# A change to a kernel

A Trainium2 kernel in raw Bass. Each change is traced through the code before it is run; then its result is given, and at the end why.

## The inputs

From the reference program:

~~~python
D_MODEL = 2048
BATCH = 1
SEQ = 256
DEPTH = 1
HEAD_DIM = 128
N_HEADS = D_MODEL // HEAD_DIM
N_FOX_HEADS = N_HEADS // 2
N_NSA_HEADS = N_HEADS - N_FOX_HEADS
NSA_GROUP = 4
NSA_KV_HEADS = N_NSA_HEADS // NSA_GROUP
D_MIX = (N_FOX_HEADS + N_NSA_HEADS) * HEAD_DIM
CMP_BLOCK = 32
CMP_STRIDE = 16
SLC_BLOCK = 64
SLC_TOPK = 16
WINDOW = 512
Q_BLOCK = 128
D_FF = -(-8 * D_MODEL // (3 * 256)) * 256
RMS_EPS = 1e-6
NEG_INF = -1e30
FORCE_SCORE = 1e9
FOX_W = N_FOX_HEADS * HEAD_DIM
NSA_W = N_NSA_HEADS * HEAD_DIM
KV_W = NSA_KV_HEADS * HEAD_DIM
IN_SPLITS = (FOX_W, FOX_W, FOX_W, N_FOX_HEADS, NSA_W, KV_W, KV_W, KV_W, KV_W, KV_W, KV_W, 3 * N_NSA_HEADS)
IN_WIDTH = sum(IN_SPLITS)
N_ATTN_HEADS = 8
ATTN_WIDTH = N_ATTN_HEADS * HEAD_DIM
N_CONV_GROUPS = 8
CONV_CH = N_CONV_GROUPS * HEAD_DIM
MIX_WIDTH = ATTN_WIDTH + CONV_CH
IN_COLS = 3 * ATTN_WIDTH + 2 * CONV_CH
CONV_K = 31
MOBA_BLOCK = 256
MOBA_TOPK = 3
Q_CHUNK = 128
N_MOD = 6
LN_EPS = 1e-5
NEG_INF_2 = -1e30
def setup_inputs(seed=0):
    out = dict(first_inputs(seed))
    for name, value in second_inputs(seed + 1).items():
        if name != "x":
            out[name + "_2"] = value
    return out
def setup_inputs(seed=0):
    import zlib
    import numpy as np
    out = dict(_drawn_inputs(seed))
    spreads = {}
    factors = {'attn_norm': 4.545,
     'fox_q_norm': 8.0,
     'fox_k_norm': 8.0,
     'nsa_q_norm': 8.0,
     'cmp_k_norm': 8.0,
     'slc_k_norm': 8.0,
     'win_k_norm': 8.0,
     'cmp_pos_k': 28.553,
     'cmp_pos_v': 7.786,
     'ffn_norm': 3.858,
     'mix_pre_g_2': 8.0,
     'mix_post_g_2': 181.127,
     'conv_b_2': 57.04,
     'conv_ln_g_2': 171.843,
     'conv_ln_b_2': 179.377,
     'ffn_pre_g_2': 182.105,
     'ffn_post_g_2': 200.0}
    for name, (base, spread) in spreads.items():
        noise = np.random.default_rng([zlib.crc32(name.encode()), seed]).standard_normal(out[name].shape)
        drawn = base * np.exp(spread * noise) if base else spread * noise
        out[name] = __import__('jax').numpy.asarray(drawn.astype(out[name].dtype))
    for name, factor in factors.items():
        out[name] = (out[name] * factor).astype(out[name].dtype)
    return out
~~~

## The kernel

This version passes the check below. Parts that the changes do not touch are left out, as marked.

~~~python
def build_two_blocks(nc, io, out):
    import concourse.bass as bass
    from concourse import mybir
    from contextlib import ExitStack
    F32, F32R = mybir.dt.float32, mybir.dt.float32r
    ACT = mybir.ActivationFunctionType
    ALU = mybir.AluOpType
    AX = mybir.AxisListType
    P = 128
    T, D = io["x"].shape[1], io["x"].shape[2]
    TT = T // P
    KD = D // P
# ... lines 13 to 17 left out
    CW = 512
    HPC = CW // HD
    KPU = 2
    NU = KD // KPU
    RAW_SLOTS, SPLIT_SLOTS = 4, 4
    SCALE = HD ** -0.5
    CMP_STRIDE, CMP_BLOCK = 16, io["cmp_pos_k"].shape[1]
    N_CMP = T // CMP_STRIDE - 1
    CONV_K, CONV_CH = io["conv_w_2"].shape[1], io["conv_w_2"].shape[2]
    CONV_G = CONV_CH // P
    BIG = 1e30
    TAB = T + P
    def wview(name):
        return io[name][0].rearrange("(k p) n -> p k n", p=P)
    W = {n: wview(n) for n in ("w_in", "w_out", "w_gate", "w_up", "w_down",
                               "w_in_2", "w_out_2", "w_gate_2", "w_up_2", "w_down_2", "ada_w_2")}
    def at(base, r, stride):
        return base if r is None else r * stride + base
    pos = {"C": 0, "U": 0, "R": 0, "A": 0}
    pending = []
    def chunk(w, n0, st, prev=None, k0=0, nu=NU, n_step=0, ada=None, **more):
        c = dict(w=w, n0=n0, n_step=n_step, st=st, prev=prev, k0=k0, nu=nu, C=pos["C"], U=pos["U"],
                 R=pos["R"], ada=None, keep=pending.pop() if pending else None, **more)
        if ada is not None and ada["half"] == 1:
            pending.append(dict(kind=ada["kind"], dst=ada["dst"], blk=ada["blk"]))
        if ada is not None:
            c["ada"] = dict(ada, A=pos["A"])
            pos["A"] += 4
        pos["C"] += 1
        pos["U"] += nu
        pos["R"] += nu
        return c
    o_ff = 3 * FOX_H * HD
    o_qn = o_ff + FOX_H
    o_kv = o_qn + NSA_H * HD
    o_gt = o_kv + 6 * NSA_G * HD
    N_SMALL = FOX_H + 3 * NSA_H
    IN1 = [(0, ("normed", "fq", 0)), (CW, ("normed", "fq", 4)), (2 * CW, ("normed", "fk", 0)),
           (3 * CW, ("normed", "fk", 4)), (4 * CW, ("value", "fv", 0)),
           (o_qn, ("normed", "nq", 0)), (o_qn + CW, ("normed", "nq", 4)), (o_kv, ("plain", "kcvc", 0)),
           (o_kv + CW, ("kv", "ks", 0)), (o_kv + 2 * CW, ("kv", "kw", 0)),
           (5 * CW, ("value", "fv", 4))]
    S_IN1 = []
    prev = None
    for n0, cons in IN1:
        S_IN1.append(chunk("w_in", n0, "act", prev))
        prev = cons
    LAST1 = prev
    SMALL_OUT = 5
    assert IN1[SMALL_OUT - 1][1][0] == "value"
    R_CMP = pos["R"]
    N_CMPU = 2 * 4
    ADA_AT = (1, 2, 5, 6)
    ADA_LATE = (4, 5, 6, 7)
    EARLY = 3
    pos["R"] += N_CMPU
    U_CMP = pos["U"]
    ada_blk = [0]
    def ada_pair(kind, col, dst, step=0, n=1):
        b = ada_blk[0]
        ada_blk[0] += n
        return [dict(kind=kind, col=col, dst=dst, blk=b, half=h, step=step) for h in range(2)]
    def out_pairs(w, dst, prev, ada, first):
        got = []
        for p in range(2):
            a = ada[p] or [None, None]
            for h in range(2):
                n = 2 * p + h
                got.append(chunk(w, n * CW, "mid", prev, ada=a[h], first=first if n == 0 else None))
                prev = ("add", dst, n, *(("sum", 1) if dst == "x" else ("gated_copy", 3)))
        return got, prev
    S_OUT1, prev = out_pairs("w_out", "x", None,
                             [ada_pair("row", 4 * CW * 2, 0), ada_pair("row", 4 * CW * 2 + CW, CW)], "mix1")
    LAST_OUT1 = prev
    KEEP_OUT1 = pending.pop()
    def ffn(tag, dst, ada_list, f):
        steps, prev, pair0 = [], None, f * (FF // CW)
        groups = [4, 4, 3]
        assert sum(groups) * CW == FF
        done = 0
        al = list(ada_list)
# ... lines 99 to 105 stand in the diff
                    assert all(blocks[q + 1][1] - blocks[q][1] == st and blocks[q + 1][0] == blocks[q][0]
                               for q in range(trips - 1))
                    a = ada_pair(blocks[0][0], blocks[0][1], blocks[0][2], st, trips)
                col = (done + j) * CW
                q = pair0 + done + j
                a1 = chunk("w_gate" + tag, col, "act", prev, n_step=CW, ada=a[0])
                a2 = chunk("w_up" + tag, col, "act", ("gate", q), n_step=CW, ada=a[1])
                if trips > 1:
                    for k, m in (("C", 2), ("U", 2 * NU), ("R", 2 * NU)):
                        pos[k] += m * (trips - 1)
                    if a[0]:
                        pos["A"] += 8 * (trips - 1)
                        pending[0]["blk"] += trips - 1
                        pending[0]["dst"] += (trips - 1) * (4 if a[0]["kind"] == "col" else CW)
                    else:
                        assert a1["keep"] is None
                return [a1, a2], ("up", q, 4 * j)
            body, nxt = pair(0, 1, prev)
            steps += body
# ... lines 125 to 131 stand in the diff
                    body, _ = pair(j, trips, nxt)
                    steps.append(dict(loop=trips, body=body))
                else:
                    body, _ = pair(j, 1, nxt)
                    steps += body
                j += trips
                nxt = ("up", pair0 + done + j - 1, 4 * (j - 1))
            prev = nxt
            kc = 4 * n
            for p in range(2):
                a = [None, None]
                if al:
                    k_, c_, d_ = al.pop(0)
                    a = ada_pair(k_, c_, d_)
                for h in range(2):
                    m = 2 * p + h
                    steps.append(chunk("w_down" + tag, m * CW, "mid", prev, k0=4 * done, nu=kc // KPU, ada=a[h],
                                       pairs=pair0 + done + n, first="ffn" if m == 0 else None))
                    how = ("copy" if dst == "y" and g == 0 else "part", None)
                    if g == len(groups) - 1:
                        how = ("sum", 2) if dst == "x" else ("gated_sum", 5)
                    prev = ("add", dst, m, *how)
            done += n
# ... lines 155 to 161 stand in the diff
           (0, ("plain", "mq", 0)), (CW, ("plain", "mq", 4)), (2 * CW, ("plain", "mk", 0)),
           (3 * CW, ("plain", "mk", 4)), (4 * CW, ("value", "mv", 0)), (5 * CW, ("value", "mv", 4))]
    S_IN2 = []
    prev = None
    CONV_POOL = [1, 2, 3]
    CONV_DVE = [g for g in range(CONV_G) if g not in CONV_POOL]
    CONV_A, CONV_B = 3, 5
    CONV_CUT = 128
    early = [(k, g) for k in range(CONV_K) for g in CONV_DVE + CONV_POOL[-1:] if g < 4]
    late = [(k, g) for k in range(CONV_K) for g in CONV_DVE if g >= 4]
    for i, (n0, cons) in enumerate(IN2):
        cv = []
        if CONV_A <= i < CONV_B:
            per = -(-len(early) // (CONV_B - CONV_A))
            cv = early[(i - CONV_A) * per:(i - CONV_A + 1) * per]
        if i >= CONV_B:
            per = -(-len(late) // (len(IN2) - CONV_B))
            cv = late[(i - CONV_B) * per:(i - CONV_B + 1) * per]
# ... lines 180 to 188 stand in the diff
    TURNS = [c for _, c in IN1 if c[0] != "value"] + [c for _, c in IN2 if c[0] not in ("value", "keep_a")]
    NORMED = [c for _, c in IN1 if c[0] in ("normed", "kv")]
    consumer_of = {}
    def note(steps, last):
        for s in steps:
            for trip in range(s.get("loop", 1)):
                for c in s.get("body", [s]):
                    p = c["prev"]
                    C = c["C"] + 2 * trip
                    if p:
                        consumer_of[C - 1] = (p[0], p[1] + trip) if p[0] in ("gate", "up") else p
        consumer_of[C] = last
    note(S_IN1, LAST1)
    note(S_OUT1, LAST_OUT1)
    note(S_FFN1, LAST_FFN1)
    note(S_IN2, LAST2)
    note(S_OUT2, LAST_OUT2)
    note(S_FFN2, LAST_FFN2)
    READ, n_free = {}, [0, 0]
    for C in range(len(consumer_of)):
        p = consumer_of[C]
        if p[0] in ("gate", "up", "glu"):
            READ[C] = (p[0], 2 * p[1] + 2)
        else:
            n_free[C % 2] += 1
            READ[C] = (("free", C % 2), n_free[C % 2])
    JOBS = []
    for h in range(FOX_H):
        JOBS.append(dict(q="fq", k="fk", v="fv", h=h, kv=h, o=h, chunk=h, first=True, last=True, gate=None,
                         table="mask", decay=True, cmp=False))
    for h in range(NSA_H):
        for b, (k, vv) in enumerate((("ks", "vs"), ("kw", "vw"))):
            JOBS.append(dict(q="nq", k=k, v=vv, h=h, kv=h // HPG, o=FOX_H + h, chunk=FOX_H + h, first=b == 0,
                             last=b == 1, gate=3 * h + 1 + b, table="alibi", decay=False, cmp=b == 1))
    N_JOB1, N_OUT_1 = len(JOBS), FOX_H + NSA_H
    for h in range(8):
        JOBS.append(dict(q="mq", k="mk", v="mv", h=h, kv=h, o=N_OUT_1 + h, chunk=h, first=True, last=True,
                         gate=None, table="mask2", decay=False, cmp=False))
    top = ExitStack()
    with top:
        def sb(name, shape, dt=F32, scope=None, side=None):
            kw = {"side": side} if side else {}
            return (scope or top).enter_context(nc.sbuf_tensor(name, shape, dt, **kw))
        def sem(name):
            return top.enter_context(nc.semaphore(name))
        x_res = sb("x_res", [P, TT, D])
        mid_hi = sb("mid_hi", [P, KD, T], F32R)
        mid_lo = sb("mid_lo", [P, KD, T], F32R)
        raw = sb("raw", [P, RAW_SLOTS, KPU, CW])
        w_hi = sb("w_hi", [P, SPLIT_SLOTS, KPU, CW], F32R)
        w_lo = sb("w_lo", [P, SPLIT_SLOTS, KPU, CW], F32R)
        ysb = sb("ysb", [P, TT, CW])
        zsb = sb("zsb", [P, TT, CW])
        ident = sb("ident", [P, P])
        ones = sb("ones", [P, P])
        consts = sb("consts", [P, 4])
        cols = sb("cols", [P, P])
        pos_cols = sb("pos_cols", [P, 2 * CMP_BLOCK])
        conv_w_cols = sb("conv_w_cols", [P, CONV_G, CONV_K + 1])
        q_gain = sb("q_gain", [P, 2])
        norm_scale = sb("norm_scale", [P, 4, KD])
        norm_shift = sb("norm_shift", [P, 4, KD])
        mod_cols = sb("mod_cols", [P, 4 * KD])
        c_act = sb("c_act", [P, KD])
        sq_sum = sb("sq_sum", [P, 6, TT, D // CW])
        mean_sq = sb("mean_sq", [P, 6, TT])
        std = sb("std", [P, 6, TT])
        rstd = sb("rstd", [P, 6, TT])
        head_ss = sb("head_ss", [P, TT * HPC])
        head_std = sb("head_std", [P, TT * HPC])
        head_rstd = sb("head_rstd", [P, TT * HPC])
        ada_bias = sb("ada_bias", [P, CW])
        right = ExitStack()
        act_hi = sb("act_hi", [P, KD, T], F32R, right, "right")
        act_lo = sb("act_lo", [P, KD, T], F32R, right, "right")
        right.close()
        right = ExitStack()
# ... lines 266 to 321 left out
        gate_row1 = sb("gate_row1", [P, D], F32, B)
# ... lines 323 to 338 left out
        y_acc = sb("y_acc", [P, TT, D], F32, Ds)
        gate_row2 = sb("gate_row2", [P, D], F32, Ds)
# ... lines 341 to 356 left out
        ss_act, ms_ready, std_ready, rstd_ready = (sem("ss_act"), sem("ms_ready"), sem("std_ready"),
                                                   sem("rstd_ready"))
# ... lines 359 to 370 left out
        ada_bias_loaded, ada_used, ada_summed, ada_out = (sem("ada_bias_loaded"), sem("ada_used"),
                                                          sem("ada_summed"), sem("ada_out"))
# ... lines 373 to 392 left out
        def wait_read(eng, C, r=None):
            key, value = READ[C]
            eng.wait_ge(READ_SEM[key], at(value, r, 2))
# ... lines 396 to 407 left out
        def keep(eng, prev, t, put, done):
# ... lines 409 to 416 left out
            elif kind == "plain" and prev[1] == "kcvc":
                put(heads["kc"][:, :, cols_t], v(0, 2), 1.0)
                put(heads["vc"][:, :, cols_t], v(2, 4), 1.0).then_inc(done, 1)
            elif kind == "plain":
# ... lines 421 to 427 left out
        def squares(i):
            return i * TT * (D // CW) - (D // CW if i else 0)
# ... lines 430 to 438 left out
        def _(sp):
# ... lines 440 to 470 left out
            def load(c, r):
                for u in range(c["nu"]):
# ... lines 473 to 483 left out
                    ada_at = ADA_LATE if c is S_OUT2[0] else ADA_AT
# ... lines 485 to 488 left out
            run(S_IN1, sp, load)
# ... lines 490 to 502 left out
            def load_out1(c, r):
                if c is c0:
# ... lines 505 to 520 left out
            run(S_FFN1, sp, load)
            run(S_IN2, sp, load)
            run(S_OUT2, sp, load)
# ... lines 524 to 526 left out
            run(S_FFN2, sp, load)
            for t in range(TT):
                for h in range(2):
                    sp.wait_ge(x_updated, 4 * (TT + t) + 2 * h + 2)
                    sp.dma_start(out[0, t * P:(t + 1) * P, h * D // 2:(h + 1) * D // 2],
                                 x_res[:, t, h * D // 2:(h + 1) * D // 2]).then_inc(out_stored, 16)
            sp.wait_ge(out_stored, 16 * 2 * TT)
        @block.gpsimd
        def _(pool):
# ... lines 536 to 574 left out
            for blk in (blk_k, blk_v):
                pads = blk[:, :, :].rearrange("p l (g n) -> p l g n", g=NSA_G)[:, :, :, N_CMP:]
# ... lines 577 to 601 left out
        def _(pe):
# ... lines 603 to 651 left out
            def consume(prev, C, r):
                if prev is None or prev[0] in ("value", "keep_a", "add", "gate"):
# ... lines 654 to 677 left out
            def gemm(c, r, before=lambda u: None, after=lambda u: None):
# ... lines 679 to 681 left out
                for u in range(nu):
# ... lines 683 to 687 left out
                    if c.get("first") == "mix2" and u < NU - CONV_G // KPU:
                        pe.wait_ge(o_lo, N_OUT_1 + KPU * (u + 1))
                    if c.get("first") == "mix2" and u >= NU - CONV_G // KPU:
                        pe.wait_ge(ln_lo, 1 if u < NU - CONV_G // KPU // 2 else 2)
                    if c.get("first") == "ffn":
# ... lines 693 to 709 left out
                    if c is S_IN1[SMALL_OUT] and u == 6:
                        small_fold()
                    if c is S_IN1[SMALL_OUT + 2] and u == 3:
# ... lines 713 to 719 left out
                    if a and a["half"] == 1 and u == 5:
                        pe.wait_ge(ada_used, at(2 * (a["A"] + 4), r, 16))
                        if a["blk"] >= 1:
                            pe.wait_ge(ada_out, at(a["blk"], r, 1))
# ... lines 724 to 741 left out
                            pe.matmul(s[:, c0:c0 + n], decay[:, t * P:(t + 1) * P],
                                      minus_eye[:, h:h + 1].to_broadcast([FOX_H, n]), start=False, stop=False)
                            ins = pe.matmul(s[:, c0:c0 + n], ident[0:FOX_H, h:h + 1].to_broadcast([FOX_H, P]),
                                            decay[:, 0:n], start=False, stop=True)
                    ins.then_inc(scored, 1)
                def turn(j):
                    pe.wait_ge(scaled, 2 * j + 2)
                    if j - j0 >= 2:
                        pe.wait_ge(p_out, j - 1)
                    for c in range(3):
                        ins = pe.transpose(bank[2 + j % 2][:, c * P:(c + 1) * P], prob[:, j % 2, c * P:(c + 1) * P],
                                           ident[:, :])
                    ins.then_inc(p_turned, 1)
                def values(j):
                    b = JOBS[j]
                    o = bank[4 + b["o"] % 2]
                    pe.wait_ge(p_out, j + 1)
                    if b["first"] and j > j0 and b["o"] - JOBS[j0]["o"] >= 2:
                        pe.wait_ge(o_lo, b["o"] - 1)
                    v = vals[b["v"]]
                    pT = probT[:, j % 2, :]
                    pe.matmul(o[:, 0:T], v[:, 0, b["kv"], :], pT[:, 0:T], start=b["first"], stop=False)
                    ins = pe.matmul(o[:, P:T], v[:, 1, b["kv"], :], pT[:, T:TAB], start=False, stop=b["last"] and not b["cmp"])
                    if b["cmp"]:
                        pe.wait_ge(cmp_pT_out, 1)
                        r0 = 32 * (b["h"] % 4)
                        ins = pe.matmul(o[:, 0:T], vcmp[r0:r0 + 32, b["kv"], :],
                                        cmp_probT[r0:r0 + 32, b["h"] // 4, :], start=False, stop=True)
                    ins.then_inc(pv_done, 1)
                for i in range(j0, j1 + 3):
                    if i < j1:
                        scores(i)
                    if j0 + 2 <= i < j1 + 2:
                        turn(i - 2)
                    if i >= j0 + 3:
                        values(i - 3)
                    hook(i)
            first_gemm(S_IN1[0], 0)
            run(S_IN1[1:], pe, gemm)
            consume(LAST1, C_IN1, None)
            wait_read(pe, C_IN1 - 2)
            wait_read(pe, C_IN1 - 1)
            pe.wait_ge(decay_ready, 1)
            pe.wait_ge(turn_out_a, len(IN1) - 2)
            pe.wait_ge(turn_out_d, len(IN1) - 2)
            def compressed(i):
                if i in (-1, 0):
                    kind, blk = i + 1, (blk_k, blk_v)[i + 1]
                    pe.wait_ge(blk_zero, kind + 1)
                    pe.wait_ge(blk_ready, kind + 1)
                    for j in range(4):
                        R = R_CMP + 4 * kind + j
                        pe.wait_ge(raw_loaded[R % RAW_SLOTS], 16 * (R // RAW_SLOTS + 1))
                        w = raw[:, R % RAW_SLOTS].rearrange("p a n -> p (a n)")
                        for l in range(8):
                            ins = pe.matmul(MISC[kind][0:64, 0:HD], blk[:, 8 * j + l, :], w[:, l * HD:(l + 1) * HD],
                                            start=(j + l == 0), stop=(j == 3 and l == 7))
                        ins.then_inc(cmp_used, 1)
                if i == 1:
                    pe.wait_ge(kc_n, 1)
                    pe.transpose(MISC[0][:, T:T + 64], kcn[:, :], ident[0:64, 0:64]).then_inc(kc_turned, 1)
                if i == 3:
                    pe.wait_ge(kc_ready, 1)
                    pe.wait_ge(vc_ready, 1)
                    for h in range(NSA_H):
                        for t in range(TT):
                            g = h // HPG
                            c0 = (t * NSA_H + h) * 32
                            ins = pe.matmul(MISC[1][:, c0:c0 + 32], heads["nq"][:, h, t * P:(t + 1) * P],
                                            kcmpT[:, 32 * g:32 * g + 32], start=True, stop=True)
                    ins.then_inc(cmp_scored, 1)
                if i == 8:
                    pe.wait_ge(cmp_p, 1)
                    for hh in range(2):
                        for t in range(TT):
                            src = cmp_prob[:, t * NSA_H + hh * 4:t * NSA_H + hh * 4 + 4, :].rearrange(
                                "p h n -> p (h n)")
                            ins = pe.transpose(MISC[0][:, (hh * TT + t) * P:(hh * TT + t + 1) * P], src, ident[:, :])
# ... lines 820 to 835 stand in the diff
                if i == N_JOB1 + 2:
                    pe.wait_ge(conv_pool, 1)
                    pe.wait_ge(conv_dve, len(early) + len(late))
                    for g in range(CONV_G):
                        ins = pe.matmul(MISC[0][:, 0:T], ones[:, :], convT[:, g, :], start=(g == 0),
                                        stop=(g == CONV_G - 1))
                    ins.then_inc(ln_sum, 1)
                if i == N_JOB1 + 5:
                    pe.wait_ge(ln_sq, 1)
                    for g in range(CONV_G):
                        ins = pe.matmul(MISC[1][:, 0:T], ones[:, :], conv_sq[:, g, :], start=(g == 0),
                                        stop=(g == CONV_G - 1))
                    ins.then_inc(ln_var, 1)
            attend(N_JOB1, len(JOBS), cost2, prob2, probT2, layer_norm)
            run(S_OUT2, pe, gemm)
            first_gemm(S_FFN2[0], 3)
            run(S_FFN2[1:], pe, gemm)
        @block.scalar
        def _(act):
            chain = [0]
            def link(ins):
                chain[0] += 1
                ins.then_inc(chain_a, 1)
                act.wait_ge(chain_a, chain[0])
            n_sq = [0]
            def square(i, t, q, src):
                act.activation(ysb[:, 0, :], src, ACT.Square, accum_out=sq_sum[:, i, t, q:q + 1]).then_inc(ss_act, 1)
                n_sq[0] += 1
                act.wait_ge(ss_act, n_sq[0])
            def root_table():
                link(act.activation(head_std[:, 0:1], consts[:, 2:3], ACT.Sqrt))
            def root(i):
                act.wait_ge(ms_ready, i + 1)
                act.activation(std[:, i, :], mean_sq[:, i, :], ACT.Sqrt, bias=consts[:, 0:1],
                               scale=1.0 / D).then_inc(std_ready, 1)
            def rows(i, i_stat):
                j = i % NU
                act.wait_ge(rstd_ready, i_stat + 1)
                if i >= 2:
                    act.wait_ge(xn_turned, i - 1)
                act.activation(ysb[:, i % 2, 0:KPU * P], x_res[:, 0, j * KPU * P:(j + 1) * KPU * P], ACT.Copy,
                               scale=rstd[:, i_stat, 0:1]).then_inc(xn_ready_a, 1)
            def first_split(c, n, i_stat):
                def norm_hi(j):
                    i = n * NU + j
                    act.wait_ge(full_ready, i + 1)
                    act.activation(act_hi[:, KPU * j:KPU * j + KPU, :].rearrange("p k t -> p (k t)"),
                                   zsb[:, i % 2, :], ACT.Copy).then_inc(act_hi_done, 1)
                def before(u):
                    if u + 1 < NU:
                        rows(n * NU + u + 1, i_stat)
                    if u >= 1:
                        norm_hi(u - 1)
                    if n == 0 and u == 1:
                        act.wait_ge(small_loaded, 32)
                        act.activation(ws[:, :, 0, :], w_small[:, :, :], ACT.Copy).then_inc(ws_split_hi, 1)
                rows(n * NU, i_stat)
                split(c, None, before)
                norm_hi(NU - 1)
            def pre(prev, C, r):
                if prev is None:
                    return
                A_, free = acc(C - 1), acc_free[(C - 1) % 2]
                kind = prev[0]
                if kind == "gate":
                    q = prev[1]
                    if q >= 1:
                        act.wait_ge(h_ready, at(2 * q, r, 2))
                    for t in range(TT):
                        ins = act.activation(ysb[:, t, :], A_[t][:, :], ACT.Silu).then_inc(sig_ready, 1)
                elif kind == "add" and prev[4] is not None:
                    _, dst, n, how, i = prev
                    for t in range(TT):
                        if how == "gated_copy":
                            square(i, t, n, A_[t][:, :])
                        else:
                            wait_read(act, C - 1)
                            d = x_res if dst == "x" else y_acc
                            square(i, t, n, d[:, t, n * CW:(n + 1) * CW])
                elif kind == "value":
# ... lines 916 to 920 left out
                elif kind == "keep_a":
# ... lines 922 to 927 left out
                elif kind == "glu":
                    for t in range(TT):
                        act.activation(zsb[:, t, :], A_[t][:, :], ACT.Sigmoid).then_inc(glu_sig, 1)
                elif kind == "plain":
# ... lines 932 to 938 left out
                elif kind in ("normed", "kv"):
# ... lines 940 to 952 left out
            def post(prev, C, r):
                if prev is None or prev[0] in ("value", "keep_a", "add", "gate"):
# ... lines 955 to 967 left out
            def split(c, r, before=lambda u: None, units=None):
                for u in units or range(c["nu"]):
# ... lines 970 to 976 left out
                    if u == 3:
                        pre(c["prev"], c["C"], r)
                    if c is S_IN1[SMALL_OUT] and u == 6:
                        act.wait_ge(cols_ready, 2)
                        act.activation(c_act[:, :], cols[:, 64:64 + KD], ACT.Silu).then_inc(c_ready, 1)
                    if c is S_IN1[SMALL_OUT + 1] and u == 6:
# ... lines 983 to 1016 left out
            for q in range(D // CW):
                square(0, 0, q, x_res[:, 0, q * CW:(q + 1) * CW])
            root(0)
            first_split(S_IN1[0], 0, 0)
            run(S_IN1[1:], act, split)
            act.wait_ge(parts_used, LAST_U["in1"])
            pre(LAST1, C_IN1, None)
            post(LAST1, C_IN1, None)
# ... lines 1025 to 1043 left out
            pre(LAST_OUT1, LAST_C["out1"], None)
            root(1)
            first_split(S_FFN1[0], 1, 1)
            run(S_FFN1[1:], act, split)
            root_table()
            pre(LAST_FFN1, LAST_C["ffn1"], None)
            root(2)
            first_split(S_IN2[0], 2, 2)
            run(S_IN2[1:], act, split)
            act.wait_ge(parts_used, LAST_U["in2"])
            pre(LAST2, LAST_C["in2"], None)
            post(LAST2, LAST_C["in2"], None)
            def layer_norm(i):
# ... lines 1057 to 1063 left out
                early_split(S_OUT2[0], i, len(JOBS))
# ... lines 1065 to 1076 left out
            split(S_OUT2[0], None, before=conv_hi, units=range(EARLY, NU))
            run(S_OUT2[1:], act, split)
            root_table()
            act.wait_ge(parts_used, LAST_U["out2"])
            pre(LAST_OUT2, LAST_C["out2"], None)
            root(3)
            for t in range(TT):
                for q in range(D // CW):
# ... lines 1085 to 1087 left out
            first_split(S_FFN2[0], 3, 4)
            run(S_FFN2[1:], act, split)
            root_table()
            pre(LAST_FFN2, LAST_C["ffn2"], None)
            root(5)
        @block.vector
        def _(dve):
# ... lines 1095 to 1144 left out
            def pre(prev, C, r):
                if prev is None:
# ... lines 1147 to 1157 left out
                if kind == "add":
# ... lines 1159 to 1161 left out
                    for t in range(TT):
# ... lines 1163 to 1166 left out
                        elif how == "copy":
# ... lines 1168 to 1193 left out
                elif kind == "glu":
# ... lines 1195 to 1199 left out
            def post(prev, C, r):
                if prev is None or prev[0] in ("value", "keep_a", "add", "gate"):
# ... lines 1202 to 1230 left out
            def ada_step(c, r, i):
# ... lines 1232 to 1234 left out
                for kk in range(KPU):
# ... lines 1236 to 1238 left out
                    if k == 0:
                        if a["blk"] >= 1:
                            dve.wait_ge(ada_summed, at(a["blk"], r, 1))
                        dve.wait_ge(ada_bias_loaded, at(16 * (a["blk"] + 1), r, 16))
# ... lines 1243 to 1247 left out
            def ada_keep(a, r):
                dve.wait_ge(ada_summed, at(a["blk"] + 1, r, 1))
                if a["kind"] == "col":
                    j0 = a["dst"]
                    dve.tensor_copy(mod_cols[:, bass.ds(at(j0, r, 4), 4)], MISC[0][:, 0:4]).then_inc(ada_out, 1)
                else:
                    row = gate_row1 if a["kind"] == "row" else gate_row2
                    o = row[:, bass.ds(at(a["dst"], r, CW), CW)]
                    dve.tensor_tensor(o, MISC[0][:, :], o, ALU.mult).then_inc(ada_out, 1)
            def split(c, r, before=lambda u: None, after=lambda u: None, units=None):
                nu = c["nu"]
                conv = list(c.get("conv", []))
                for u in units or range(nu):
# ... lines 1261 to 1270 left out
                    for _ in range(-(-len(conv) // (nu - u))):
                        conv_step(*conv.pop(0))
                    ada_at = ADA_LATE if c in (S_OUT1[0], S_OUT2[0]) else ADA_AT
                    if c["ada"] and u in ada_at:
                        ada_step(c, r, ada_at.index(u))
                    if u == 2 and c is S_OUT1[2]:
# ... lines 1277 to 1279 left out
                    if c is S_IN1[SMALL_OUT + 1] and u == 3:
# ... lines 1281 to 1283 left out
                    if u == 3:
                        pre(c["prev"], c["C"], r)
                    if c is S_IN1[SMALL_OUT] and u == 3:
# ... lines 1287 to 1289 left out
                    if c is S_IN1[SMALL_OUT + 1] and u == 3:
# ... lines 1291 to 1295 left out
                    if c is S_IN1[SMALL_OUT + 2] and u == 1:
# ... lines 1297 to 1302 left out
                    if c is S_IN1[SMALL_OUT + 2] and u == 6:
# ... lines 1304 to 1313 left out
            def attend(j0, j1, cost, prob, row_min, row_sum, row_inv, hook=lambda i: None):
                for i in range(j0, j1 + 4):
# ... lines 1316 to 1326 left out
                    if j0 < i <= j1:
# ... lines 1328 to 1331 left out
                        if b["gate"] is not None:
# ... lines 1333 to 1343 left out
            def gated_add(i_stat, base):
                for t in range(TT):
                    for q in range(D // CW):
                        cols_q = slice(q * CW, (q + 1) * CW)
                        dve.scalar_tensor_tensor(x_res[:, t, cols_q], y_acc[:, t, cols_q], rstd[:, i_stat, t:t + 1],
                                                 x_res[:, t, cols_q], ALU.mult, ALU.add).then_inc(x_updated, 1)
                dve.wait_ge(x_updated, base + TT * (D // CW))
            dve.wait_ge(x_loaded[1], 16)
            for q in range(D // CW):
                x_q = x_res[:, 1, q * CW:(q + 1) * CW]
                link(dve.tensor_tensor_reduce(zsb[:, 1, :], x_q, x_q, 1.0, 0.0, ALU.mult, ALU.add,
                                              sq_sum[:, 0, 1, q:q + 1]))
            mean_root(0)
            rows(0, 0)
            dve.wait_ge(cols_turned, 1)
            dve.tensor_copy(cols[:, 0:110], MISC[0][:, 0:110]).then_inc(cols_ready, 1)
            dve.tensor_copy(pos_cols[:, :], MISC[0][:, 128:192])
            dve.tensor_copy(conv_w_cols[:, :, 0:CONV_K],
                            MISC[1][:, 0:32 * CONV_G].rearrange("p (g k) -> p g k", k=32)[:, :, 0:CONV_K]).then_inc(
                cols_ready, 1)
            dve.wait_ge(cols_ready, 2)
            dve.tensor_scalar(q_gain[:, 0:1], cols[:, 80:81], -SCALE, None, ALU.mult)
            dve.tensor_scalar(q_gain[:, 1:2], cols[:, 82:83], -SCALE, None, ALU.mult)
            link(dve.tensor_copy(norm_scale[:, 0:2, :].rearrange("p n k -> p (n k)"), cols[:, 0:2 * KD]))
            dve.wait_ge(tables_made, 1)
            first_split(S_IN1[0], 0, 0)
            run(S_IN1[1:], dve, split)
            dve.wait_ge(parts_used, U_CMP)
            dve.wait_ge(gates_ready, 1)
            def compressed(i):
                if i in (-2, -1):
                    kind, blk, src = ((0, blk_k, "kc"), (1, blk_v, "vc"))[i + 2]
                    for g in range(NSA_G):
                        for j in range(2):
                            tok = heads[src][:, g, CMP_STRIDE * j:CMP_STRIDE * (j + N_CMP)].rearrange(
                                "p (n l) -> p l n", l=CMP_STRIDE)
                            pc = pos_cols[:, kind * CMP_BLOCK + 16 * j:kind * CMP_BLOCK + 16 * j + 16]
                            ins = dve.tensor_tensor(blk[:, 16 * j:16 * j + 16, 32 * g:32 * g + N_CMP], tok,
                                                    pc.unsqueeze(2).to_broadcast([P, 16, N_CMP]), ALU.add)
                    ins.then_inc(blk_ready, 1)
                early_split(S_OUT1[0], i, N_JOB1)
                if i == 0:
                    dve.wait_ge(kc_std, 1)
                    link(dve.reciprocal(kc_ss[:, 2:3], kc_ss[:, 1:2]))
                    dve.tensor_scalar(kcn[:, :], MISC[0][0:64, 0:HD], kc_ss[:, 2:3], None, ALU.mult).then_inc(kc_n, 1)
                if i == 2:
                    dve.wait_ge(cmp_used, 8)
                    dve.wait_ge(tables_made, 2)
                    for q in range(4):
                        for g in range(NSA_G):
                            ins = dve.tensor_copy(vcmp[32 * q:32 * q + 16, g, :], MISC[1][32 * g:32 * g + 16, 0:HD])
                    ins.then_inc(vc_ready, 1)
                    dve.wait_ge(kc_turned, 1)
                    dve.tensor_scalar(kcmpT[:, :], MISC[0][:, T:T + 64], cols[:, 83:84], None, ALU.mult).then_inc(
                        kc_ready, 1)
                if i == 4:
                    dve.wait_ge(cmp_scored, 1)
                    link(dve.tensor_tensor(cmp_cost[:, :, :].rearrange("p h n -> p (h n)"), MISC[1][:, :],
                                           cmp_tab[:, :, :, :].rearrange("p t h n -> p (t h n)"), ALU.add))
                    link(dve.tensor_reduce(cmp_min[:, :], cmp_cost[:, :, :], AX.X, ALU.min))
                    dve.tensor_tensor(cmp_cost[:, :, :], cmp_cost[:, :, :],
                                      cmp_min[:, :].unsqueeze(2).to_broadcast([P, TT * NSA_H, 32]),
                                      ALU.subtract).then_inc(cmp_shift, 1)
                if i == 6:
                    dve.wait_ge(cmp_exp, 1)
                    probs4 = cmp_prob[:, :, :].rearrange("p (t h) n -> p t h n", t=TT)
                    link(dve.tensor_tensor(probs4, probs4,
                                           cmp_ok[:, :, :].unsqueeze(2).to_broadcast([P, TT, NSA_H, 32]), ALU.mult))
                    link(dve.tensor_reduce(cmp_sum[:, :], cmp_prob[:, :, :], AX.X, ALU.add))
                    link(dve.tensor_scalar(cmp_sum[:, :], cmp_sum[:, :], 1e-30, None, ALU.max))
                    link(dve.reciprocal(cmp_min[:, :], cmp_sum[:, :]))
                    link(dve.tensor_tensor(cmp_min[:, :].rearrange("p (t h) -> p t h", t=TT),
                                           cmp_min[:, :].rearrange("p (t h) -> p t h", t=TT),
                                           gates[:, :, :].rearrange("p t (h b) -> p t h b", b=3)[:, :, :, 0], ALU.mult))
                    dve.tensor_tensor(cmp_prob[:, :, :], cmp_prob[:, :, :],
                                      cmp_min[:, :].unsqueeze(2).to_broadcast([P, TT * NSA_H, 32]),
                                      ALU.mult).then_inc(cmp_p, 1)
            compressed(-2)
            compressed(-1)
            attend(0, N_JOB1, cost1, prob1, row_min1, row_sum1, row_inv1, compressed)
            dve.wait_ge(c_ready, 1)
            split(S_OUT1[0], None, units=range(EARLY, NU))
# ... lines 1426 to 1434 stand in the diff
            first_split(S_FFN1[0], 1, 1)
# ... lines 1436 to 1442 stand in the diff
                link(dve.scalar_tensor_tensor(norm_scale[:, 2 + i, :], mod_cols[:, sc:sc + KD], 1.0,
                                              cols[:, (2 + i) * KD:(3 + i) * KD], ALU.add, ALU.mult))
            dve.wait_ge(uT_zero, 1)
            first_split(S_IN2[0], 2, 2)
            run(S_IN2[1:], dve, split)
            dve.wait_ge(parts_used, LAST_U["in2"])
            pre(LAST2, LAST_C["in2"], None)
            post(LAST2, LAST_C["in2"], None)
            def layer_norm(i):
                if i == N_JOB1 + 3:
                    dve.wait_ge(ln_sum, 1)
                    link(dve.tensor_scalar(conv_mu[:, :], MISC[0][:, 0:T], 1.0 / CONV_CH, None, ALU.mult))
                    dve.tensor_tensor(convT[:, :, :], convT[:, :, :],
                                      conv_mu[:, :].unsqueeze(1).to_broadcast([P, CONV_G, T]),
                                      ALU.subtract).then_inc(ln_d, 1)
                early_split(S_OUT2[0], i, len(JOBS))
                if i == len(JOBS) + 1:
                    dve.wait_ge(ln_std, 1)
                    dve.reciprocal(conv_rs[:, :], conv_rs[:, :]).then_inc(ln_d, 1)
                if i == len(JOBS) + 3:
                    dve.wait_ge(ln_d, 2)
                    for half in range(2):
                        part = convT[:, half * CONV_G // 2:(half + 1) * CONV_G // 2, :]
                        dve.tensor_tensor(part, part, conv_rs[:, :].unsqueeze(1).to_broadcast([P, CONV_G // 2, T]),
                                          ALU.mult).then_inc(ln_y, 1)
            def conv_lo(u):
                if u in (EARLY + 1, EARLY + 3):
                    half = (u - EARLY) // 2
                    k0, k1 = half * CONV_G // 2, (half + 1) * CONV_G // 2
                    dve.wait_ge(ln_hi, half + 1)
                    dve.tensor_tensor(mid_lo[:, CONV_G + k0:CONV_G + k1, :], convT[:, k0:k1, :],
                                      mid_hi[:, CONV_G + k0:CONV_G + k1, :].bitcast(F32), ALU.subtract).then_inc(
                        ln_lo, 1)
# ... lines 1476 to 1482 stand in the diff
            dve.wait_ge(gate_loaded, 32)
            first_split(S_FFN2[0], 3, 4)
            run(S_FFN2[1:], dve, split)
            last_add(LAST_FFN2, LAST_C["ffn2"], S_FFN2[-1]["U"] + S_FFN2[-1]["nu"])
            mean_root(5)
            dve.wait_ge(y_gated, TT * (D // CW))
            gated_add(5, TT * (D // CW))
INPUTS = ["x", "attn_norm", "w_in", "fox_forget_bias", "fox_q_norm", "fox_k_norm", "nsa_q_norm", "cmp_k_norm",
          "slc_k_norm", "win_k_norm", "cmp_pos_k", "cmp_pos_v", "cmp_w_k", "cmp_w_v", "w_out", "ffn_norm",
          "w_gate", "w_up", "w_down", "c_2", "ada_w_2", "ada_b_2", "mix_pre_g_2", "mix_post_g_2", "w_in_2",
          "conv_w_2", "conv_b_2", "conv_ln_g_2", "conv_ln_b_2", "w_out_2", "ffn_pre_g_2", "ffn_post_g_2",
          "w_gate_2", "w_up_2", "w_down_2"]
def kernel(**inputs):
    import numpy as np
    import concourse.bacc as bacc
    from concourse import mybir
    from concourse.bass_utils import run_bass_kernel_spmd
    nc = bacc.Bacc("TRN2", target_bir_lowering=False, num_devices=1)
    arrays, io = {}, {}
    for name in INPUTS:
        a = np.ascontiguousarray(inputs[name])
        arrays[f"in_{name}"] = a
        io[name] = nc.dram_tensor(f"in_{name}", a.shape, mybir.dt.from_np(a.dtype), kind="ExternalInput").ap()
    shape = inputs["x"].shape
    out = nc.dram_tensor("out_x", shape, mybir.dt.float32, kind="ExternalOutput").ap()
    build_two_blocks(nc, io, out)
    r = run_bass_kernel_spmd(nc, [arrays], core_ids=[0])
    return r.results[0]["out_x"]
~~~

## The check

Each version is built for the chip and then run in the instruction-level simulator with its race detector on. The run must end, and the outputs must be finite and agree with the reference within bounds. A version can fail by a data race, a semaphore race, a deadlock, NaN or inf, wrong values, a read of memory that it has not written, or a refusal by the build. The simulator fills memory that was never written with NaN and refuses most reads of bytes that still belong to an earlier tile.

## Change 1, to the kernel above

~~~diff
--- before.py
+++ after.py
@@ -99,7 +99,9 @@
         for g, n in enumerate(groups):
             def pair(j, trips, prev):
                 a = [None, None]
-                if al:
+                if al and al[0] is None:
+                    al.pop(0)
+                elif al:
                     blocks = [al.pop(0) for _ in range(min(trips, len(al)))]
                     assert len(blocks) == trips
                     st = blocks[1][1] - blocks[0][1] if trips > 1 else 0
@@ -125,7 +127,7 @@
             j = 1
             while j < n:
                 trips = 1
-                while j + trips < n and (not al or (len(al) > trips and al[trips][0] == al[0][0]
+                while j + trips < n and (not al or pending and (len(al) > trips and al[trips][0] == al[0][0]
                                          and al[trips][1] - al[trips - 1][1] == CW)):
                     trips += 1
                 if trips > 1:
@@ -155,7 +157,7 @@
         return steps, prev
     col_blocks = [("col", part * D + q * CW, (i * 4 + q) * 4) for i, part in enumerate((0, 1, 3, 4))
                   for q in range(4)]
-    S_FFN1, LAST_FFN1 = ffn("", "x", col_blocks + [("row", 2 * D + 2 * CW, 2 * CW)], 0)
+    S_FFN1, LAST_FFN1 = ffn("", "x", [None] + col_blocks, 0)
     KEEP_FFN1 = pending.pop()
     IN2 = [(3 * 1024, ("keep_a", 0)), (4 * 1024, ("glu", 0)), (3 * 1024 + CW, ("keep_a", 1)),
            (4 * 1024 + CW, ("glu", 1)),
@@ -180,9 +182,10 @@
         S_IN2.append(chunk("w_in_2", n0, "act", prev, conv=cv))
         prev = cons
     LAST2 = prev
-    S_OUT2, LAST_OUT2 = out_pairs("w_out_2", "y", None, [ada_pair("row", 2 * D + 3 * CW, 3 * CW), None], "mix2")
-    S_FFN2, LAST_FFN2 = ffn("_2", "y", [("row2", 5 * D + q * CW, q * CW) for q in range(4)], 1)
-    C_IN1, C_IN2 = len(S_IN1), S_IN2[0]["C"]
+    S_OUT2, LAST_OUT2 = out_pairs("w_out_2", "y", None, [ada_pair("row", 2 * D + q * CW, q * CW) for q in (2, 3)], "mix2")
+    KEEP_OUT2 = pending.pop()
+    S_FFN2, LAST_FFN2 = ffn("_2", "y", [None] + [("row2", 5 * D + q * CW, q * CW) for q in range(4)], 1)
+    C_IN1 = len(S_IN1)
     LAST_C = {"in1": C_IN1, "out1": S_OUT1[-1]["C"] + 1, "ffn1": S_FFN1[-1]["C"] + 1,
               "in2": S_IN2[-1]["C"] + 1, "out2": S_OUT2[-1]["C"] + 1, "ffn2": S_FFN2[-1]["C"] + 1}
     LAST_U = {"in1": U_CMP, "out2": S_OUT2[-1]["U"] + NU, "in2": S_IN2[-1]["U"] + NU}
@@ -820,16 +823,14 @@
                     ins.then_inc(cmp_pT, 1)
             compressed(-1)
             attend(0, N_JOB1, cost1, prob1, probT1, compressed)
-            def flush_acc(C):
-                wait_read(pe, C - 2)
-                wait_read(pe, C - 1)
             run(S_OUT1, pe, gemm)
             first_gemm(S_FFN1[0], 1)
             run(S_FFN1[1:], pe, gemm)
             first_gemm(S_IN2[0], 2)
             run(S_IN2[1:], pe, gemm)
             consume(LAST2, LAST_C["in2"], None)
-            flush_acc(LAST_C["in2"])
+            wait_read(pe, LAST_C["in2"] - 2)
+            wait_read(pe, LAST_C["in2"] - 1)
             pe.wait_ge(turn_out_a, len(TURNS))
             pe.wait_ge(turn_out_d, len(TURNS))
             def layer_norm(i):
@@ -1426,9 +1427,10 @@
             run(S_OUT1[1:], dve, split)
             def last_add(prev, C, U, kept=None):
                 dve.wait_ge(parts_used, U)
-                pre(prev, C, None)
                 if kept:
                     ada_keep(kept, None)
+                    dve.wait_ge(ada_out, kept["blk"] + 1)
+                pre(prev, C, None)
                 wait_read(dve, C - 1)
             last_add(LAST_OUT1, LAST_C["out1"], S_OUT1[-1]["U"] + NU, KEEP_OUT1)
             mean_root(1)
@@ -1436,7 +1438,7 @@
             run(S_FFN1[1:], dve, split)
             last_add(LAST_FFN1, LAST_C["ffn1"], S_FFN1[-1]["U"] + S_FFN1[-1]["nu"], KEEP_FFN1)
             mean_root(2)
-            dve.wait_ge(ada_out, 16)
+            dve.wait_ge(ada_out, KEEP_FFN1["blk"] + 1)
             for i in range(2):
                 sh, sc = 2 * i * KD, (2 * i + 1) * KD
                 dve.tensor_copy(norm_shift[:, 2 + i, :], mod_cols[:, sh:sh + KD])
@@ -1476,7 +1478,7 @@
             attend(N_JOB1, len(JOBS), cost2, prob2, row_min2, row_sum2, row_inv2, layer_norm)
             split(S_OUT2[0], None, before=conv_lo, units=range(EARLY, NU))
             run(S_OUT2[1:], dve, split)
-            last_add(LAST_OUT2, LAST_C["out2"], LAST_U["out2"])
+            last_add(LAST_OUT2, LAST_C["out2"], LAST_U["out2"], KEEP_OUT2)
             mean_root(3)
             gated_add(3, 0)
             mean_root(4)
~~~

### Trace

1. Hunks in order.
- `pair`: a `None` entry in `al` gives a pair without ada work.
- `while`: a multi-trip loop with ada now also needs `pending`.
- FFN1 list: `[None] + col_blocks`; the row block at 2D+2CW leaves.
- OUT2: row blocks q=2,3; new `KEEP_OUT2`. FFN2: `[None]` plus four `row2` blocks. `C_IN2` dropped.
- PE: `flush_acc` inlined as two `wait_read` calls.
- `last_add`: `ada_keep` moves ahead of `pre`, followed by a wait on `ada_out`.
- The `ada_out` wait of 16 becomes `KEEP_FFN1["blk"] + 1`.
- OUT2's `last_add` gets `KEEP_OUT2`. Touched: `MISC[0]`, `gate_row1`, `gate_row2`, `mod_cols`, `ada_summed`, `ada_out`.

2. FFN1, group 0 (n=4). OUT1 took blocks 0 and 1, and `KEEP_OUT1 = pending.pop()` emptied `pending`. Block counter is 2. `pair(0,1)` pops `None`: both chunks have ada None and keep None. At j=1, `al` is nonempty and `pending` is empty, so trips=1: b0 is blk 2, and its second chunk appends {blk 2, dst 0}. At j=2, `pending` holds it; al[1]-al[0]=512, so trips=2, stopped by j+2=4. Body: b1, b2 = blk 3, 4. The body's first chunk keeps blk 2, dst 0.

3. Is the keep inside the loop right per trip? `ada_keep` uses `at(j0, r, 4)` and `at(a["blk"] + 1, r, 1)`. Trip 0 keeps blk 2 at dst 0 on `ada_summed`>=3; trip 1 keeps blk 3 at dst 4 on >=4. After the loop, `pending[0]["blk"] += trips - 1` gives 4, and dst 4+4=8, which is b2. Without the new `pending` term the loop would have started at j=1 with no keep in its body, and blocks would have been lost. The term prevents that.

4. Rest of FFN1. Downs of group 0: b3, b4 (blk 5, 6). Group 1: pair 0 takes b5 (blk 7) and keeps b4. j=1: b6, b7 are 512 apart, while b8-b7 is 6144-3584, so trips=2 (blk 8, 9), with keeps b5 then b6 at dst 20 and 24. j=3: b8 (blk 10), keep b7 at dst 28. Its `prev` is `4 * (j - 1)` = 8, the slot of pair 2: correct. Downs: b9, b10. Group 2 (n=3): b11; loop b12, b13; downs b14, b15 (blk 16, 17). `al` is empty, and KEEP_FFN1 is blk 17, dst 60.

5. Do positions stay affine for the shifted loops? One trip adds 2 to C, 16 to U and R, 8 to A. 16 is a multiple of the 4 raw slots, C parity is kept, and `ada_used` stride 16 is 2*8. PE's `at(a["blk"], r, 1)` moves by one per trip, matching one keep per trip. All closed.

6. Group 2 downs have nu = 12//2 = 6, while `ADA_AT` holds 6. Could ada step 3 be missing? By the same hand run, the version before put b15 and the row block in those same four chunks with nu=6, and PE's wait for `2 * (a["A"] + 4)` was met there. The handling is in left-out lines; neither chunk shape nor ada shape changes, so the diff adds no new case.

7. OUT2: rows q=2,3 become blk 18, 19. Chunks 0, 1 work on blk 18; chunk 2 keeps it; chunks 2, 3 work on blk 19. `pending` then holds blk 19 and is popped. S_OUT2[0] finds `pending` empty, since KEEP_FFN1 was popped. Is `gate_row1` complete before each use? The add for n=2 sits at u=3 of chunk 3, after the keep that belongs to chunk 2. The add for n=3 sits in `last_add`.

8. Same-engine visibility. The Trainium skill on VectorE says a following read without a semaphore can be stale. For n=3, `dve.wait_ge(ada_out, kept["blk"] + 1)` waits for 20 before `pre`: 20 keeps have been issued (blk 0..19), so it is both reachable and exact. With the old order (`pre` first) block 3 would have been ungated; the move closes that. For n=2, the keep precedes about a chunk of splits. Four split slots force DVE to follow PE through `parts_used`, and PE reads units that DVE split after the keep, which orders it.

9. Could the reorder deadlock? `ada_keep` needs `ada_summed` >= 20, which comes from PE at u=5 of chunk 3. There PE waits `ada_out` >= 19, the keep in chunk 2, and `ada_used`, already issued by DVE splits. `last_add` first waits for `parts_used` over that whole chunk. No cycle. For OUT1 the values are 2 and 2; for FFN1, 18 and 18.

10. `MISC[0]` after OUT2: might `first_gemm(S_FFN2[0], 3)` overwrite blk 19 before DVE reads it? Its rows depend on `rstd_ready`: ACT's `rows` waits for `i_stat + 1`=5, given by `mean_root(4)` after `last_add` and `gated_add`. DVE's own rows come later still. The order holds whichever bank the turns use.

11. FFN2: blk 20..23. Pair 0 None; j=1: r0; j=2: loop r1, r2 with keeps r0, r1 at dst 0 and 512; pending becomes r2 at 1024. Down p=0 takes r3 and keeps r2; down p=1 keeps r3. Then `al` and `pending` are empty; group 1 loops three trips and `assert a1["keep"] is None` holds. `gated_sum` happens only in group 2, so `gate_row2` is complete long before, and `gate_loaded` >= 32 comes before the first keep.

12. `dve.wait_ge(ada_out, 18)` before reading `mod_cols`: exactly the keeps of blk 0..17, so the last column block is covered. The old 16 would now have been too weak right behind the final keep.

13. Names: `flush_acc` had its shown call replaced by the same two waits. `C_IN2` has no printed use; a use in left-out lines cannot be ruled out. `C_IN1` remains. No new buffer is made and each moved `ada_keep` uses DVE reading one PSUM input, which is legal.

14. Weighing: block count stays 24, every block is summed once and kept once, and all waits have exact suppliers. The riskiest new access is DVE's read of `gate_row1` block 3 in the last OUT2 add; `dve.wait_ge(ada_out, kept["blk"] + 1)` closes it. The forecast is a pass.

Verdict before the run: it passes the check (chance of passing: 89 in 100).

### Result

The version passed the check.

## Why change 1 passed

A near version failed with a data race:

~~~text
RaceCondition: Single-core race (core 0)
READ(gate_row1) without proper synchronization with prior op WRITE(gate_row1) which is DVE instruction #1578, but this READ is only synchronized with DVE instructions through #1577.
Prior Instruction I-20043 : DVE TensorTensor wait:S[ada_summed]>=20 out=[dt.float32@gate_row1_set+1536:[[2048, 128], [1, 512]]] in=[dt.float32@bank6_set:[[512, 128], [1, 512]], dt.float32@gate_row1_set+1536:[[2048, 128], [1, 512]]] op=AluOpType.mult  update:S[ada_out]++1
[cut]
~~~

From that version to this one:

~~~diff
--- before.py
+++ after.py
@@ -1430,4 +1430,5 @@
                 if kept:
                     ada_keep(kept, None)
+                    dve.wait_ge(ada_out, kept["blk"] + 1)
                 pre(prev, C, None)
                 wait_read(dve, C - 1)
@@ -1438,5 +1439,5 @@
             last_add(LAST_FFN1, LAST_C["ffn1"], S_FFN1[-1]["U"] + S_FFN1[-1]["nu"], KEEP_FFN1)
             mean_root(2)
-            dve.wait_ge(ada_out, 16)
+            dve.wait_ge(ada_out, KEEP_FFN1["blk"] + 1)
             for i in range(2):
                 sh, sc = 2 * i * KD, (2 * i + 1) * KD
~~~

The weakest point is the last OUT2 block. `S_OUT2` now carries ada blocks 18 and 19. `KEEP_OUT2` is block 19, whose `ada_keep` multiplies `gate_row1` columns 1536 to 2047 in place. `last_add` then calls `pre`, whose add for n=3 is the likely reader of those columns; its lines are left out.

In the near version nothing stood between the two. Its message names the write: DVE `TensorTensor`, waiting `S[ada_summed]>=20`, output at `gate_row1_set+1536`, instruction #1578. The later read was synchronized only through #1577. The printed part of the message does not show the reading instruction; it is likely the n=3 gated operation in `pre`.

The passing version adds `dve.wait_ge(ada_out, kept["blk"] + 1)`, here `ada_out` >= 20. Keeps 0 to 19 make exactly 20 increments, so the wait is met only after #1578 has completed.

The rule comes from the message and from the Trainium skill on VectorE: program order on one engine does not make a read after write safe. The other changed wait, for `mod_cols`, asks for 18; the wait inside `last_add` after FFN1 already asks for 18, so it is redundant for the final keep.

On a chip. No chip run of this version is shown, and a pass in the simulator leaves that open.

The trace in hindsight. The forecast was right. Step 8 decided it: it named the n=3 read of `gate_row1`, the value 20 and the wait that closes it, and the near run confirms that this wait is needed.

Step 12 is false in "The old 16 would now have been too weak right behind the final keep": `last_add(LAST_FFN1, ...)` now waits for 17 + 1 = 18 first, so 16 afterwards would be covered (not run).

Step 6 rested on left-out ada lines, step 8's n=2 argument on left-out split and keep placement, and step 10 on the left-out `mean_root` body. Step 13's doubt about `C_IN2` is settled by the completed run.

To carry over. When a deferred write such as `ada_keep` is moved directly before its reader on the same VectorE queue, check for a wait on that write's own increment, with the value recounted for the last block.
